# Per-layer embedding input of the final stage: transposed by block-ordered loads and a VectorE 32x32 transpose instead of TensorE transposes through PSUM

A Trainium2 kernel in raw Bass, reviewed for correctness before it was run.

## The reference

~~~python
import math
import jax, jax.numpy as jnp
from jax import lax
import numpy as np
D_MODEL = 1024
BATCH = 1
SEQ = 2048
DEPTH = 1
PLE_DIM = 256
RWKV_HEADS = 8
RWKV_HEAD_DIM = 64
RWKV_WIDTH = RWKV_HEADS * RWKV_HEAD_DIM
DECAY_LORA = 64
AAA_LORA = 64
MV_LORA = 32
GATE_LORA = 128
LNX_EPS = 64e-5
SWA_Q_HEADS = 8
SWA_KV_HEADS = 2
SWA_HEAD_DIM = 64
SWA_GROUP = SWA_Q_HEADS // SWA_KV_HEADS
SWA_WIDTH = SWA_Q_HEADS * SWA_HEAD_DIM
SWA_KV_WIDTH = SWA_KV_HEADS * SWA_HEAD_DIM
WINDOW = 128
BLOCK = 128
ATTN_SCALE = 1.0 / math.sqrt(SWA_HEAD_DIM)
REL_BUCKETS = 32
REL_MAX_DIST = 128
MIX_WIDTH = RWKV_WIDTH + SWA_WIDTH
D_FF = 4 * D_MODEL
NORM_EPS = 1e-6
RWKV_COLS = 3 * RWKV_WIDTH + DECAY_LORA + AAA_LORA + GATE_LORA
SWA_COLS = SWA_WIDTH + 2 * SWA_KV_WIDTH
IN_COLS = RWKV_COLS + SWA_COLS
kernel_name = "hymba_rwkv7_swa_sink_hybrid"
def rms_norm(x, g):
    xf = x.astype(jnp.float32)
    y = xf * lax.rsqrt(jnp.mean(xf * xf, axis=-1, keepdims=True) + NORM_EPS)
    return (y * g.astype(jnp.float32)).astype(x.dtype)
def token_shift(z, mu):
    prev = jnp.concatenate([jnp.zeros_like(z[:, :1]), z[:, :-1]], axis=1)
    return z + (prev - z) * mu
def t5_causal_bucket(dist):
    max_exact = REL_BUCKETS // 2
    n = jnp.maximum(dist, 0)
    nf = jnp.maximum(n, 1).astype(jnp.float32)
    large = max_exact + (jnp.log(nf / max_exact) / math.log(REL_MAX_DIST / max_exact)
                         * (REL_BUCKETS - max_exact)).astype(jnp.int32)
    large = jnp.minimum(large, REL_BUCKETS - 1)
    return jnp.where(n < max_exact, n, large)
def rwkv7_scan(r, decay, k, v, kk, a):
    def step(state, inp):
        r_t, w_t, k_t, v_t, kk_t, a_t = inp
        sa = jnp.einsum('bhvk,bhk->bhv', state, -kk_t)
        state = (state * w_t[:, :, None, :]
                 + sa[..., None] * (kk_t * a_t)[:, :, None, :]
                 + v_t[..., None] * k_t[:, :, None, :])
        y = jnp.einsum('bhvk,bhk->bhv', state, r_t)
        return state, y
    B, S, H, N = r.shape
    xs = tuple(jnp.swapaxes(t, 0, 1) for t in (r, decay, k, v, kk, a))
    s0 = jnp.zeros((B, H, N, N), jnp.float32)
    _, y = lax.scan(step, s0, xs)
    return jnp.swapaxes(y, 0, 1)
def swa_sink_attention(q, k, v, sinks, rel_bias):
    B, S = q.shape[0], q.shape[1]
    nb = S // BLOCK
    f32 = jnp.float32
    qb = q.astype(f32).reshape(B, nb, BLOCK, SWA_KV_HEADS, SWA_GROUP, SWA_HEAD_DIM)
    kb = k.astype(f32).reshape(B, nb, BLOCK, SWA_KV_HEADS, SWA_HEAD_DIM)
    vb = v.astype(f32).reshape(B, nb, BLOCK, SWA_KV_HEADS, SWA_HEAD_DIM)
    def with_prev(t):
        prev = jnp.concatenate([jnp.zeros_like(t[:, :1]), t[:, :-1]], axis=1)
        return jnp.concatenate([prev, t], axis=2)
    kw, vw = with_prev(kb), with_prev(vb)
    qi = jnp.arange(BLOCK)[:, None] + BLOCK
    ki = jnp.arange(2 * BLOCK)[None, :]
    dist = qi - ki
    blk = jnp.arange(nb)[:, None, None]
    valid = (dist >= 0) & (dist < WINDOW) & (blk * BLOCK + ki[None] - BLOCK >= 0)
    bias = rel_bias.astype(f32)[t5_causal_bucket(dist)]
    bias = jnp.transpose(bias, (2, 0, 1)).reshape(SWA_KV_HEADS, SWA_GROUP, BLOCK, 2 * BLOCK)
    logits = jnp.einsum('bnqhgd,bnkhd->bnhgqk', qb, kw) * ATTN_SCALE + bias
    logits = jnp.where(valid[None, :, None, None], logits, -jnp.inf)
    sink = sinks.astype(f32).reshape(SWA_KV_HEADS, SWA_GROUP)[None, None, :, :, None, None]
    m = jnp.maximum(jnp.max(logits, axis=-1, keepdims=True), sink)
    e = jnp.exp(logits - m)
    probs = e / (jnp.sum(e, axis=-1, keepdims=True) + jnp.exp(sink - m))
    out = jnp.einsum('bnhgqk,bnkhd->bnqhgd', probs, vw)
    return out.reshape(B, S, SWA_WIDTH).astype(q.dtype)
def setup_inputs(seed: int = 0) -> dict:
    key = jax.random.key(seed)
    ks = iter(jax.random.split(key, 40))
    f32 = jnp.float32
    def nrm(shape, scale):
        return jax.random.normal(next(ks), shape, f32) * scale
    def gain(shape):
        return 1.0 + nrm(shape, 0.05)
    L, Lm1 = DEPTH, DEPTH - 1
    return {
        "x": nrm((BATCH, SEQ, D_MODEL), 1.0),
        "p": nrm((DEPTH, BATCH, SEQ, PLE_DIM), 1.0),
        "norm_mix_g": gain((L, D_MODEL)),
        "w_in": nrm((L, D_MODEL, IN_COLS), D_MODEL ** -0.5),
        "mu_shift": jax.random.uniform(next(ks), (L, RWKV_COLS), f32),
        "w0": jax.random.uniform(next(ks), (L, RWKV_WIDTH), f32, -5.0, 0.0),
        "w_up": nrm((L, DECAY_LORA, RWKV_WIDTH), 0.1),
        "a0": nrm((L, RWKV_WIDTH), 0.1),
        "a_up": nrm((L, AAA_LORA, RWKV_WIDTH), 0.5 * AAA_LORA ** -0.5),
        "g_up": nrm((L, GATE_LORA, RWKV_WIDTH), GATE_LORA ** -0.5),
        "vres_down": nrm((Lm1, D_MODEL, MV_LORA), D_MODEL ** -0.5),
        "mu_vres": jax.random.uniform(next(ks), (Lm1, MV_LORA), f32),
        "v0": 1.0 + nrm((Lm1, RWKV_WIDTH), 0.1),
        "vres_up": nrm((Lm1, MV_LORA, RWKV_WIDTH), 0.5 * MV_LORA ** -0.5),
        "k_k": 0.85 + nrm((L, RWKV_WIDTH), 0.05),
        "k_a": 1.0 + nrm((L, RWKV_WIDTH), 0.05),
        "r_k": nrm((L, RWKV_HEADS, RWKV_HEAD_DIM), 0.1),
        "lnx_g": gain((L, RWKV_WIDTH)),
        "lnx_b": nrm((L, RWKV_WIDTH), 0.01),
        "sinks": nrm((L, SWA_Q_HEADS), 1.0),
        "rel_bias": nrm((REL_BUCKETS, SWA_Q_HEADS), 0.5),
        "w_out": nrm((L, MIX_WIDTH, D_MODEL), MIX_WIDTH ** -0.5),
        "norm_mlp_g": gain((L, D_MODEL)),
        "w_ff_up": nrm((L, D_MODEL, D_FF), D_MODEL ** -0.5),
        "w_ff_down": nrm((L, D_FF, D_MODEL), D_FF ** -0.5),
        "ple_proj": nrm((L, PLE_DIM, D_MODEL), PLE_DIM ** -0.5),
        "ple_norm_g": gain((L, D_MODEL)),
        "ple_gate": nrm((L, D_MODEL, D_MODEL), D_MODEL ** -0.5),
        "final_norm_g": gain((D_MODEL,)),
    }
def reference(x, p, norm_mix_g, w_in, mu_shift, w0, w_up, a0, a_up, g_up,
              vres_down, mu_vres, v0, vres_up, k_k, k_a, r_k, lnx_g, lnx_b,
              sinks, rel_bias, w_out, norm_mlp_g, w_ff_up, w_ff_down,
              ple_proj, ple_norm_g, ple_gate, final_norm_g):
    f32 = jnp.float32
    B, S = x.shape[0], x.shape[1]
    H, N = RWKV_HEADS, RWKV_HEAD_DIM
    v_first = None
    for i in range(DEPTH):
        h = rms_norm(x, norm_mix_g[i])
        w_cols = w_in[i]
        if i > 0:
            w_cols = jnp.concatenate([w_cols, vres_down[i - 1]], axis=1)
        z = h @ w_cols
        zs = token_shift(z[..., :RWKV_COLS].astype(f32), mu_shift[i].astype(f32))
        o = np.cumsum([RWKV_WIDTH, RWKV_WIDTH, RWKV_WIDTH, DECAY_LORA, AAA_LORA])
        r, k, v = zs[..., :o[0]], zs[..., o[0]:o[1]], zs[..., o[1]:o[2]]
        xw, xa, xg = zs[..., o[2]:o[3]], zs[..., o[3]:o[4]], zs[..., o[4]:]
        w = -jax.nn.softplus(-(w0[i].astype(f32) + jnp.tanh(xw) @ w_up[i].astype(f32))) - 0.5
        decay = jnp.exp(-jnp.exp(w))
        if i == 0:
            v_first = v
        else:
            zv = token_shift(z[..., IN_COLS:].astype(f32), mu_vres[i - 1].astype(f32))
            v = v + (v_first - v) * jax.nn.sigmoid(v0[i - 1].astype(f32) + zv @ vres_up[i - 1].astype(f32))
        a = jax.nn.sigmoid(a0[i].astype(f32) + xa @ a_up[i].astype(f32))
        g = jax.nn.sigmoid(xg) @ g_up[i].astype(f32)
        kk = (k * k_k[i].astype(f32)).reshape(B, S, H, N)
        kk = kk / jnp.maximum(jnp.linalg.norm(kk, axis=-1, keepdims=True), 1e-12)
        k = k * (1.0 + (a - 1.0) * k_a[i].astype(f32))
        rh, kh, vh = r.reshape(B, S, H, N), k.reshape(B, S, H, N), v.reshape(B, S, H, N)
        y = rwkv7_scan(rh, decay.reshape(B, S, H, N), kh, vh, kk, a.reshape(B, S, H, N))
        ym = jnp.mean(y, axis=-1, keepdims=True)
        yv = jnp.mean(jnp.square(y - ym), axis=-1, keepdims=True)
        y = ((y - ym) * lax.rsqrt(yv + LNX_EPS)).reshape(B, S, RWKV_WIDTH)
        y = (y * lnx_g[i].astype(f32) + lnx_b[i].astype(f32)).reshape(B, S, H, N)
        y = y + jnp.sum(rh * kh * r_k[i].astype(f32), axis=-1, keepdims=True) * vh
        rwkv_out = (y.reshape(B, S, RWKV_WIDTH) * g).astype(x.dtype)
        zq = z[..., RWKV_COLS:RWKV_COLS + SWA_WIDTH].reshape(B, S, SWA_Q_HEADS, SWA_HEAD_DIM)
        zk = z[..., RWKV_COLS + SWA_WIDTH:RWKV_COLS + SWA_WIDTH + SWA_KV_WIDTH].reshape(B, S, SWA_KV_HEADS, SWA_HEAD_DIM)
        zvv = z[..., RWKV_COLS + SWA_WIDTH + SWA_KV_WIDTH:IN_COLS].reshape(B, S, SWA_KV_HEADS, SWA_HEAD_DIM)
        swa_out = swa_sink_attention(zq, zk, zvv, sinks[i], rel_bias)
        x = x + jnp.concatenate([rwkv_out, swa_out], axis=-1) @ w_out[i]
        u = rms_norm(x, norm_mlp_g[i])
        x = x + jnp.square(jax.nn.relu(u @ w_ff_up[i])) @ w_ff_down[i]
        e = rms_norm(p[i] @ ple_proj[i], ple_norm_g[i])
        x = x + e * jax.nn.sigmoid(x @ ple_gate[i])
    return rms_norm(x, final_norm_g)
_drawn_inputs = setup_inputs
def setup_inputs(seed=0):
    import zlib
    import numpy as np
    out = dict(_drawn_inputs(seed))
    spreads = {}
    factors = {'w_up': 3.183,
     'a0': 3.799,
     'k_k': 14.715,
     'k_a': 2.73,
     'lnx_g': 3.455,
     'lnx_b': 30.276,
     'sinks': 8.0,
     'ple_norm_g': 3.36,
     'rel_bias': 3.228}
    for name, (base, spread) in spreads.items():
        noise = np.random.default_rng([zlib.crc32(name.encode()), seed]).standard_normal(out[name].shape)
        drawn = base * np.exp(spread * noise) if base else spread * noise
        out[name] = __import__('jax').numpy.asarray(drawn.astype(out[name].dtype))
    for name, factor in factors.items():
        out[name] = (out[name] * factor).astype(out[name].dtype)
    return out
~~~

## The kernel before

This version passed the check below.

Parts that the change does not touch are left out, as marked.

~~~python
from contextlib import ExitStack
import numpy as np
import concourse.bass as bass
from concourse import mybir
F32 = mybir.dt.float32
F32R = mybir.dt.float32r
ALU = mybir.AluOpType
ACT = mybir.ActivationFunctionType
AX = mybir.AxisListType
P = 128
SEQ, D, PLE, FF = 2048, 1024, 256, 4096
DK = D // P
TILES = SEQ // P
HEADS, HD = 8, 64
RW = HEADS * HD
PAIRS = RW // P
RWT = 14
ZT = 20
CH = 64
BUCKETS = 32
PADC = P
DECAY = float(np.exp(-0.5))
NEG = -1e30
NORM_EPS, LNX_EPS = 1e-6, 64e-5
EXT = 3 * P
HG, HGD = 4, FF // 4
TBK = 512
BLOCKS = SEQ // TBK
TPB = TBK // P
SUB = 32
LEVELS = 5
PV = {}
# ... lines 33 to 37 left out
NPV = _at
CC = {}
# ... lines 40 to 44 left out
NCC = _at
def shape_constants():
# ... lines 47 to 60 left out
    put("chunk_start", np.tile(np.arange(P) % CH != 0, (P, 1)))
# ... lines 62 to 93 left out
NORM_PE = upto("turn", 4)
NORM_DVE = [f"{s}{j}" for j in range(TPB) for s in ("inv", "xn")] + upto("lo", DK)
NORM_ACT = [f"{s}{j}" for j in range(TPB) for s in ("ss", "rms")] + upto("hi", DK)
PROJ_PE = upto("z", ZT)
PROJ_ACT = upto("copy", ZT)
PROJ_DVE = [f"{s}{f}" for f in range(RWT) for s in ("first", "diff", "zs", "keep")]
MIX_PE = (["lora", "gate", "norm", "spread", "bonus", "beta", "alpha", "kappa"] + upto("score", 4) + ["av", "keys", "att0", "mz0", "mz1",
           "mz2", "turn0", "mz3", "pv0", "att1", "mz4", "q", "b", "turn1", "pv1", "uw",
           "sa0", "grow0", "sa1", "grow1", "y_in", "y", "out"])
MIX_ACT = ["tanh", "sig_g", "kk_sq", "sw", "av", "nrm", "kk_wide", "p_inc", "p_inv", "p_exc", "gate", "beta_t", "avt", "vk",
# ... lines 104 to 107 left out
MIX_DVE = (["cum", "ascale", "kk_max", "kk_inv", "v_t", "kk", "alpha", "beta", "rk", "kappa", "ends", "rho", "yb", "alpha_t", "kappa_t"]
           + upto("mask", 4) + ["init", "up0", "m0"] + logits_of(0) + level_of(1) + level_of(2) + probs_of(0) + level_of(3)
           + level_of(4) + logits_of(1) + [f"z{LEVELS}", "inv_t", "inv", "q"] + probs_of(1)
           + ["b", "wT", "sa0", "grow0", "state0", "sa1", "grow1", "state1", "y_sum", "y_mean", "y", "y_var", "y_inv", "y_norm", "rw"])
MIX_POOL = ["kk_raw", "cumx", "kmod", "kka", "xt64", "y_sq", "rw_yb", "rw_gate"]
MIX_STEPS = 26
def per_group(step, tail):
    out = []
    for g in range(HG):
        out += step(g, "up") + (tail if g == HG - 1 else []) + step(g, "down")
    return out
FIN_PE = (each("out", 2, 4) + upto("turn", DK)
          + per_group(lambda g, s: [f"up{g}_{i}" for i in range(8)] if s == "up" else [f"down{g}_{n}_{j}" for n in range(2) for j in range(4)],
                      ["pt"])
          + each("ple", 2, 4) + upto("xt", DK) + each("gate", 2, 4))
FIN_PE.insert(FIN_PE.index("up0_0") + 1, "inv_row")
for _turned, _last in (("turn0", "out1_3"), ("xt0", "ple1_3")):
    FIN_PE.remove(_turned)
    FIN_PE.insert(FIN_PE.index(_last), _turned)
FIN_ACT = (upto("ss0_", 4) + upto("ss1_", 3) + upto("hi", 4) + ["ss1_3"] + [f"hi{k}" for k in range(4, DK)] + ["rms", "inv_row"]
           + per_group(lambda g, s: [f"{s}{g}_{i}" for i in range(8) for s in ("square", "exact")] if s == "up" else [], upto("p_hi", 2))
           + each("e_copy", 2, 4)[:-1] + ["x2_hi0", "e_copy1_3"] + [f"x2_hi{k}" for k in range(1, DK)] + [f"{s}{j}" for s in ("ess", "erms") for j in range(4)]
           + each("sig", 2, 4))
FIN_DVE = (each("out_add", 2, 4) + upto("lo", 4) + ["ss"] + [f"lo{k}" for k in range(4, DK)] + ["inv"]
           + per_group(lambda g, s: [f"{s}{g}_{i}" for i in range(8) for s in ("relu", "h_lo")] if s == "up"
                       else [f"down_add{g}_{n}_{j}" for n in range(2) for j in range(4)], upto("p_lo", 2))
           + upto("x2_lo", DK) + [f"{s}{j}" for j in range(4) for s in ("einv", "e_norm")]
           + [f"{s}{n}_{j}" for n in range(2) for j in range(4) for s in ("gmul", "x_add")])
END_ACT = upto("sum0_", 4) + ["sum1_0", "rms0"] + [f"{s}{j - (s == 'left')}" for j in range(1, 4) for s in ("sum1_", "rms", "left")] + ["left3"]
END_DVE = upto("gained", 4) + ["rest"] + [f"{s}{j}" for j in range(4) for s in ("inv", "right")]
LAST_ACT = upto("fss", 4) + upto("frms", 4)
LAST_DVE = [f"{s}{j}" for j in range(4) for s in ("finv", "fout")]
FIN_CHUNKS = 8 + HG * 16 + 2 + 8
BESIDE_PROJ = (5, 5, 7, 7, 7, 8, 9, 11, 13, 14, 16, 18, 19, 21, 24, 26, 27, 27, 28, 29, 30, 30, 30, 30, 32, 33, 34, 35, 36, 39, 40, 41,
               41, 43, 44, 45, 46, 48, 53, 55, 57, 59, 60, 62, 64, 65, 68, 69, 70, 70, 73, 73, 75, 76, 78, 79, 79, 81, 81, 82, 83, 84,
               85, 86, 86, 87, 88, 89, 89, 89, 89, 89, 89, 89, 89, 89, 91, 92, 93, 93, 95, 96, 97, 99, 99, 100, 101, 101, 103, 105,
               106, 107, 109, 111, 112, 113, 114, 115, 116, 116, 117, 118, 119, 119)
BESIDE_FIN = (1, 2, 3, 4, 4, 6, 6, 8, 12, 13, 14, 17, 19, 21, 24, 26, 27, 29, 30, 31, 32, 33, 33, 34, 36, 38, 38, 39, 41, 42, 42, 44,
# ... lines 146 to 172 left out
STAGES = {}
# ... lines 174 to 177 left out
def finish_layer(nc, x, p, mixT, out, params, consts, ple_g, final_g, w_out, w_up, w_down, w_ple, w_gate, first_block):
# ... lines 179 to 181 left out
    with ExitStack() as ctx:
        sb = lambda n, s, d=F32: ctx.enter_context(nc.sbuf_tensor(n, s, d))
        sem = lambda n: ctx.enter_context(nc.semaphore(n))
        ps = ctx.enter_context(nc.psum_tensor("ps", [P, 8, 512], F32))
        par, con = sb("par", [P, NPV]), sb("con", [P, NCC])
        raw = raw_f[:, :, :, :].rearrange("p s k f -> p (s k f)").rearrange("p (r c) -> p r c", r=4)
        w_hi, w_lo = sb("w_hi", [P, 2, 1024], F32R), sb("w_lo", [P, 2, 1024], F32R)
        act_hi, act_lo = sb("act_hi", [P, DK, TBK], F32R), sb("act_lo", [P, DK, TBK], F32R)
        h_hi, h_lo = sb("h_hi", [P, DK, TBK], F32R), sb("h_lo", [P, DK, TBK], F32R)
        e, xr = stage_f, sb("x", [P, TPB, D])
        inv_row = e[:, 0, 0:TBK]
        tmp = sb("tmp", [P, 2, 512])
        line = sb("line", [P, 2 * (TBK + 4)])
        zraw = line[:, :].rearrange("p (a t) -> p a t", a=2)
        pin, gain = line[:, 0:D].rearrange("p (j d) -> p j d", j=TPB), line[:, 0:D]
        edge = sb("edge", [P, RWT])
        stat = sb("stat", [P, 6, TPB])
        eps, lnx_eps = sb("eps", [P, 1]), sb("lnx_eps", [P, 1])
        ones = sb("ones", [P, P])
        bias, sink = sb("bias", [P, HEADS, 2 * P]), sb("sink", [P, HEADS])
        lora, gup = sb("lora", [P, RW]), sb("gup", [P, RW])
        ln = sb("ln", [P, 2, PAIRS])
        omka = sb("omka", [P, PAIRS])
        zs = sb("zs", [P, RWT, P])
        qT, kvT = sb("qT", [P, PAIRS, P]), sb("kvT", [P, 2, 2 * P])
        work = sb("work", [P, 7, RW])
        four = lambda i: work[:, i, :].rearrange("p (f t) -> p f t", f=PAIRS)
# ... lines 209 to 265 left out
        CONSTS = 7
        proj_chunk = lambda b, f: b * ZT + f
        fin_chunk = lambda b, i: BLOCKS * ZT + b * FIN_CHUNKS + i
        LAST_CHUNK = fin_chunk(BLOCKS - 1, FIN_CHUNKS - 1)
# ... lines 270 to 289 left out
        with nc.Block() as block:
            @block.sync
            def _(sp):
# ... lines 293 to 302 left out
                def load_x_tiles(b):
                    for j in range(TPB) if b else (0, 2):
                        if b:
                            sp.wait_ge(*norm_dve.done(b - 1, f"xn{j}"))
                        sp.dma_start(xr[:, j, :], x[b * TBK + j * P:b * TBK + (j + 1) * P, :]).then_inc(x_tile_in[j], 16)
                def stored_z(t):
                    for s in range(2):
                        sp.wait_ge(z_stored[s], 16 * (ZT // 2) * (t // TPB + 1))
                def load_qkv(t):
                    stored_z(t)
# ... lines 313 to 321 left out
                def load_v(t):
                    stored_z(t)
                    for i in range(P // SUB):
                        cols = slice(PADC + t * P + i * SUB, PADC + t * P + (i + 1) * SUB)
                        sp.dma_start(kappa_t[sub32(i), :].rearrange("d (b t) -> d b t", t=SUB),
                                     zT[8:12, :, cols].rearrange("f (b d) t -> d (f b) t", d=SUB)).then_inc(v_in, 16)
                def load_h(b):
                    sp.wait_ge(rw_stored, 16 * TPB * (b + 1))
                    sp.wait_ge(att_stored, 16 * TPB * (b + 1))
                    sp.wait_ge(*(fin_pe.done(b - 1, f"down{HG - 1}_1_3") if b else proj_pe.done(2, f"z{ZT - 1}")))
                    sp.dma_start(h_lo[:, :, :].bitcast(F32), mixT[:, :, b * TBK:(b + 1) * TBK].rearrange("k p t -> p k t")).then_inc(h_in, 16)
                def norm(b):
                    load_x_tiles(b)
# ... lines 335 to 339 left out
                def proj(b):
                    for f in range(ZT):
# ... lines 342 to 345 left out
                        sp.wait_ge(*(proj_dve.done(b, f"zs{f}") if f < RWT else proj_act.done(b, f"copy{f}")))
                        sp.dma_start(zT[f, :, PADC + b * TBK:PADC + (b + 1) * TBK], tmp[:, f % 2, :]).then_inc(z_stored[f % 2], 16)
                        if b == BLOCKS - 1 and f == 15:
                            load_h(0)
# ... lines 350 to 376 left out
                def fin(b):
# ... lines 378 to 382 left out
                    for i in range(8):
                        chunk()
                        yield
                        if i == 0:
                            if b:
                                sp.wait_ge(*fin_dve.done(b - 1, "x_add1_3"))
                            else:
                                sp.wait_ge(*norm_dve.done(BLOCKS - 1, "xn3"))
                            sp.dma_start(xr[:, :, :], x[b * TBK:(b + 1) * TBK, :].rearrange("(j p) d -> p j d", p=P)).then_inc(x_in, 16)
                        if i == 5:
                            if b:
                                store_out(b - 1)
                            else:
                                sp.wait_ge(*proj_dve.done(BLOCKS - 1, f"keep{RWT - 1}"))
                            sp.dma_start(pin, p[b * TBK:(b + 1) * TBK, :].rearrange("(j p) d -> p j d", p=P)).then_inc(p_in, 16)
                        yield
                    for r in range(4):
                        yield
                    for g in range(HG):
                        for i in range(8):
                            chunk()
                            yield
                            yield
                        if g == HG - 1:
                            yield
                        for i in range(8):
                            chunk()
                            yield
                            if g == HG - 1 and i == 0:
                                sp.wait_ge(*fin_pe.done(b, "pt"))
                                load_gain(ple_g)
                            yield
                    for i in range(2):
                        chunk()
                        yield
                        yield
                    for r in range(4):
                        yield
                    for i in range(8):
                        chunk()
                        yield
                        if i == 0 and b < BLOCKS - 1:
                            load_h(b + 1)
                        if i == 3:
                            sp.wait_ge(*fin_dve.done(b, "e_norm3"))
                            load_gain(final_g)
                        yield
                def load_gain(of):
                    sp.dma_start(gain, of.broadcast_to([P, D])).then_inc(gain_in, 16)
                def store_out(b):
                    for j in range(TPB):
                        if b < BLOCKS - 1:
                            sp.wait_ge(*last_dve.done(b, f"fout{j}"))
                        else:
                            sp.wait_ge(*end_act.done(0, f"left{j}"))
                            sp.wait_ge(*end_dve.done(0, f"right{j}"))
                        sp.dma_start(out[b * TBK + j * P:b * TBK + (j + 1) * P, :], e[:, j, :]).then_inc(out_stored, 16)
                whole_program(norm, proj, mix, fin)
                store_out(BLOCKS - 1)
                sp.wait_ge(out_stored, 16 * TPB * BLOCKS)
            @block.gpsimd
            def _(pool):
                G = nc.gpsimd
# ... lines 446 to 453 left out
                def mix(t):
                    r, k = zs[:, 0:4, :], zs[:, 4:8, :]
                    for step in range(MIX_STEPS):
# ... lines 457 to 461 left out
                        if step == 2:
                            pool.wait_ge(*mix_dve.done(t, "cum"))
                            G.tensor_tensor(four(SW), four(CUM), four(SW), ALU.subtract).then_inc(mix_pool.mark("cumx"), 1)
                            pool.wait_ge(*mix_dve.done(t, "ascale"))
                            G.tensor_tensor(four(KM), k, four(KM), ALU.mult).then_inc(mix_pool.mark("kmod"), 1)
# ... lines 467 to 509 left out
            def _(pe):
                T = nc.tensor
                used = 0
                def begin(n):
                    nonlocal used
                    assert used == n
                    used += 1
                    pe.wait_ge(w_lo_done, n + 1)
                    return n % 2
                def norm_round(b, r):
                    if r == 0:
                        for j in range(TPB):
                            pe.wait_ge(*norm_dve.done(b, f"xn{j}"))
                    else:
                        pe.wait_ge(*norm_dve.done(b, f"lo{2 * r - 1}"))
                    for k in (2 * r, 2 * r + 1):
                        for j in range(TPB):
# ... lines 527 to 764 left out
                def fin(b):
                    done = lambda marks, step: pe.wait_ge(*marks.done(b, step))
                    at = 0
                    def chunk():
# ... lines 769 to 771 left out
                    def by_tokens(s, hi, lo, k0, j, first, final, name, opens):
# ... lines 773 to 780 left out
                        if final:
                            mm.then_inc(fin_pe.mark(name), 1)
                    def turn(name, low, k):
                        if k >= 4:
                            done(fin_dve, f"{low}{(0, 1, 2, 4)[k - 4]}")
                        for j in range(4):
                            mm = T.transpose(ps[:, turn_bank(k), j * P:(j + 1) * P], xr[:, j, k * P:(k + 1) * P], ident)
                        mm.then_inc(fin_pe.mark(f"{name}{k}"), 1)
                    for n in range(2):
                        for c in range(4):
                            s = chunk()
                            if n == 0:
                                pe.wait_ge(*h_dve.done(b, f"lo{c}"))
                            for j in range(4):
                                if c == 0:
                                    if n:
                                        done(fin_dve, f"out_add0_{j}")
                                    elif b:
                                        pe.wait_ge(*fin_act.done(b - 1, f"sig1_{j}"))
                                    else:
                                        pe.wait_ge(*(proj_act.done(BLOCKS - 1, f"copy{ZT - 2 + j}") if j < 2 else
                                                     norm_dve.done(BLOCKS - 1, f"lo{DK - 1}")))
                                if n == 1 and c == 3 and j == 3:
# ... lines 804 to 808 left out
                    def up_half(s, g, i, half):
# ... lines 810 to 819 left out
                        if half:
                            mm.then_inc(fin_pe.mark(f"up{g}_{i}"), 1)
                    for r in range(4):
                        if r < 2:
# ... lines 824 to 835 left out
                    for g in range(HG):
                        for i in range(8):
# ... lines 838 to 843 left out
                                done(fin_dve, f"relu{g}_{i - 4}")
                            if g or i:
                                up_half(s, g, i, 0)
                            yield
                            up_half(s, g, i, 1)
                            if g == 0 and i == 0:
                                done(fin_dve, "inv")
                                for j in range(4):
                                    mm = T.transpose(ps[:, 2, j * P:(j + 1) * P], stat[:, 1, j:j + 1].broadcast_to([P, P]), ident)
                                mm.then_inc(fin_pe.mark("inv_row"), 1)
                            yield
                        if g == HG - 1:
                            pe.wait_ge(p_in, 16 * (b + 1))
                            done(fin_dve, f"relu{g}_4")
                            done(fin_dve, f"relu{g}_5")
                            for k in range(2):
                                for j in range(4):
                                    mm = T.transpose(ps[:, k, j * P:(j + 1) * P], pin[:, j, k * P:(k + 1) * P], ident)
                            mm.then_inc(fin_pe.mark("pt"), 1)
                            yield
                        for n in range(2):
                            for c in range(4):
                                s = chunk()
                                if n == 0:
                                    done(fin_dve, f"h_lo{g}_{2 * c + 1}")
                                for j in range(4):
                                    if c == 0:
                                        if n:
                                            done(fin_dve, f"down_add{g}_0_{j}")
                                        elif g == HG - 1 and j < 2:
                                            done(fin_dve, f"p_lo{j}")
                                        else:
                                            done(fin_dve, f"relu{g}_{last_up(g, j)}")
                                    by_tokens(s, h_hi, h_lo, 2 * c, j, c == 0, c == 3, f"down{g}_{n}_{j}", j == 0)
                                    if j % 2:
                                        yield
                    for n in range(2):
                        s = chunk()
                        if n == 0:
                            done(fin_dve, "p_lo1")
                        for j in range(4):
                            done(*((fin_act, f"e_copy0_{j}") if n else (fin_dve, f"down_add{HG - 1}_1_{j}")))
                            if n and j == 3:
                                done(fin_act, "e_copy1_0")
                                turn("xt", "x2_lo", 0)
                            by_tokens(s, act_hi, act_lo, 6, j, True, True, f"ple{n}_{j}", j == 0)
                            if j % 2:
                                yield
                    for r in range(4):
                        if r < 2:
                            for k in (2 * r, 2 * r + 1) if r else (1,):
                                done(fin_act, f"e_copy1_{k}")
# ... lines 896 to 919 left out
            def _(act):
                S = nc.scalar
                def high(n, freed=None):
# ... lines 923 to 927 left out
                    elif n >= 2:
                        act.wait_ge(w_used, n)
                    S.activation(w_hi[:, n % 2, :], raw[:, n % 4, :], ACT.Copy).then_inc(w_hi_done, 1)
                def norm_sums(b, j):
                    act.wait_ge(x_tile_in[j], 16 * (b + 1))
# ... lines 933 to 938 left out
                def norm_high(b, r):
                    act.wait_ge(*norm_pe.done(b, f"turn{r}"))
                    for k in (2 * r, 2 * r + 1):
                        S.activation(hT[b % 2][0][:, k, :], ps[:, norm_bank(b, k), :], ACT.Copy, scale=gain_of[0][:, k:k + 1]).then_inc(
                            norm_act.mark(f"hi{k}"), 1)
                def split_mix(b, c):
                    if c == 0:
                        act.wait_ge(h_in, 16 * (b + 1))
                    S.activation(h_hi[:, 2 * c:2 * c + 2, :], h_lo[:, 2 * c:2 * c + 2, :].bitcast(F32), ACT.Copy).then_inc(h_act.mark(f"hi{c}"), 1)
                def norm(b):
                    act.wait_ge(set_up, 2)
# ... lines 950 to 957 left out
                def bias_rows(f):
                    if f == 1:
                        act.wait_ge(ext_ps, 1)
                        S.activation(ext, ps[0:HEADS, M0, 0:EXT], ACT.Copy).then_inc(ext_sb, 1)
                        act.wait_ge(ext_sb, 1)
                        act.dma_start(bass.AP(skew, 0, [[P * EXT, HEADS], [1, EXT]]), ext).then_inc(row_st, 16)
# ... lines 964 to 999 left out
                def mix(t):
# ... lines 1001 to 1013 left out
                    for step in range(MIX_STEPS):
# ... lines 1015 to 1028 left out
                        if step == 2:
                            after(mix_dve, "kk_inv")
                            S.activation(alpha_t[:, :].rearrange("p (h d) -> p h d", h=HEADS), over(knorm[:, :], HD), ACT.Copy).then_inc(
                                mix_act.mark("kk_wide"), 1)
                            after(mix_dve, "cum")
# ... lines 1034 to 1045 left out
                        if step == 8:
# ... lines 1047 to 1049 left out
                            else:
                                after(mix_pe, "keys")
                                S.activation(vk[:, 1, :], pv_ps[:, 0:P], ACT.Copy)
                                S.activation(vk[:, 0, :], pv_ps[:, P:2 * P], ACT.Copy).then_inc(mix_act.mark("vk"), 1)
                        if step in (9, 13):
                            exps(step // 13)
# ... lines 1056 to 1064 left out
                def fin(b):
# ... lines 1066 to 1071 left out
                    def sums(n, j):
                        done(fin_dve, f"out_add{n}_{j}")
                        if n or j:
                            done(fin_act, f"ss{(4 * n + j - 1) // 4}_{(j - 1) % 4}")
                        S.activation(tmp[:, 0, :], xr[:, j, n * 512:(n + 1) * 512], ACT.Square, accum_out=stat[:, 4 + n, j:j + 1]).then_inc(
                            fin_act.mark(f"ss{n}_{j}"), 1)
                    for i in range(8):
# ... lines 1079 to 1092 left out
                    for r in range(4):
# ... lines 1094 to 1097 left out
                        for k in (2 * r, 2 * r + 1):
                            done(fin_pe, f"turn{k}")
                            S.activation(act_hi[:, k, :], ps[:, turn_bank(k), :], ACT.Copy, scale=gain_of[1][:, k:k + 1]).then_inc(fin_act.mark(f"hi{k}"), 1)
                        yield
                    done(fin_dve, "ss")
                    S.activation(stat[:, 5, :], stat[:, 4, :], ACT.Sqrt, scale=1.0 / D, bias=eps[:, 0:1]).then_inc(fin_act.mark("rms"), 1)
                    for g in range(HG):
                        for i in range(8):
                            if g or i:
                                chunk()
                            yield
                            if g == 0 and i == 0:
                                done(fin_pe, "inv_row")
                                if b:
                                    act.wait_ge(out_stored, 16 * TPB * b)
                                S.activation(inv_row, ps[:, 2, :], ACT.Copy).then_inc(fin_act.mark("inv_row"), 1)
                            done(fin_dve, f"relu{g}_{i}")
                            S.activation(h_hi[:, i, :], tmp[:, i % 2, :], ACT.Square).then_inc(fin_act.mark(f"square{g}_{i}"), 1)
                            S.activation(tmp[:, i % 2, :], tmp[:, i % 2, :], ACT.Square).then_inc(fin_act.mark(f"exact{g}_{i}"), 1)
                            yield
                        if g == HG - 1:
                            done(fin_pe, "pt")
                            for k in range(2):
                                S.activation(act_hi[:, 6 + k, :], ps[:, k, :], ACT.Copy).then_inc(fin_act.mark(f"p_hi{k}"), 1)
                            yield
                        for i in range(8):
                            chunk()
                            yield
                            yield
                    def x2_high(k):
                        done(fin_pe, f"xt{k}")
                        S.activation(act_hi[:, k, :], ps[:, turn_bank(k), :], ACT.Copy).then_inc(fin_act.mark(f"x2_hi{k}"), 1)
                    for n in range(2):
                        chunk()
                        yield
                        for j in range(4):
                            if n and j == 3:
                                x2_high(0)
                            done(fin_pe, f"ple{n}_{j}")
                            S.activation(e[:, j, n * 512:(n + 1) * 512], ps[:, j, :], ACT.Copy).then_inc(fin_act.mark(f"e_copy{n}_{j}"), 1)
                        yield
                    for r in range(4):
# ... lines 1140 to 1144 left out
                    for i in range(8):
# ... lines 1146 to 1162 left out
                        if i % 4 == 3:
                            n = i // 4
                            for j in range(4):
                                done(fin_pe, f"gate{n}_{j}")
                                if n or j >= 2:
                                    done(fin_dve, f"gmul{n if j >= 2 else n - 1}_{(j + 2) % 4}")
                                S.activation(tmp[:, j % 2, :], ps[:, j, :], ACT.Sigmoid).then_inc(fin_act.mark(f"sig{n}_{j}"), 1)
                        yield
                junk = tmp[:, :, :].rearrange("p a t -> p (a t)")
# ... lines 1172 to 1175 left out
                def end_left(j):
                    act.wait_ge(*end_dve.done(0, f"inv{j}"))
                    act.wait_ge(*end_dve.done(0, f"gained{j}"))
                    S.activation(e[:, j, 0:512], xr[:, j, 0:512], ACT.Copy, scale=stat[:, 3, j:j + 1]).then_inc(end_act.mark(f"left{j}"), 1)
                def last_sum(b, j, to):
                    act.wait_ge(*fin_dve.done(b, f"x_add1_{j}"))
# ... lines 1182 to 1217 left out
            def _(dve):
                V = nc.vector
                def low(n):
                    if n > LAST_CHUNK:
                        return
                    dve.wait_ge(w_hi_done, n + 1)
                    V.tensor_tensor(w_lo[:, n % 2, :], raw[:, n % 4, :], w_hi[:, n % 2, :].bitcast(F32), ALU.subtract).then_inc(w_lo_done, 1)
                def norm_scale(b, j):
                    dve.wait_ge(*norm_act.done(b, f"rms{j}"))
# ... lines 1227 to 1279 left out
                def mix(t):
# ... lines 1281 to 1330 left out
                    for step in range(MIX_STEPS):
# ... lines 1332 to 1446 left out
                        if step == 21:
# ... lines 1448 to 1452 left out
                            V.tensor_tensor(y.rearrange("p (f a v) -> p f a v", a=2, v=HD), y_ps,
                                            ysum[:, :].rearrange("p (f a) -> p f a", a=2).unsqueeze(3).broadcast_to([P, PAIRS, 2, HD]),
                                            ALU.subtract).then_inc(mix_dve.mark("y"), 1)
                        if step == 22:
                            after(mix_pool, "y_sq")
# ... lines 1458 to 1470 left out
                def fin(b):
# ... lines 1472 to 1492 left out
                    for r in range(4):
# ... lines 1494 to 1496 left out
                        for k in (2 * r, 2 * r + 1):
                            done(fin_act, f"hi{k}")
                            V.scalar_tensor_tensor(act_lo[:, k, :], ps[:, turn_bank(k), :], gain_of[1][:, k:k + 1], act_hi[:, k, :].bitcast(F32),
                                                   ALU.mult, ALU.subtract).then_inc(fin_dve.mark(f"lo{k}"), 1)
                        yield
                    done(fin_act, "rms")
                    V.reciprocal(stat[:, 1, :], stat[:, 5, :]).then_inc(fin_dve.mark("inv"), 1)
                    for g in range(HG):
                        for i in range(8):
                            chunk()
                            yield
                            if g == 0 and i == 0:
                                done(fin_act, "inv_row")
                            done(fin_pe, f"up{g}_{i}")
                            V.scalar_tensor_tensor(tmp[:, i % 2, :], ps[:, up_bank(g, i), :], 0.0, inv_row, ALU.max, ALU.mult).then_inc(
                                fin_dve.mark(f"relu{g}_{i}"), 1)
                            done(fin_act, f"exact{g}_{i}")
                            V.tensor_tensor(h_lo[:, i, :], tmp[:, i % 2, :], h_hi[:, i, :].bitcast(F32), ALU.subtract).then_inc(
                                fin_dve.mark(f"h_lo{g}_{i}"), 1)
                            yield
                        if g == HG - 1:
                            for k in range(2):
                                done(fin_act, f"p_hi{k}")
                                V.tensor_tensor(act_lo[:, 6 + k, :], ps[:, k, :], act_hi[:, 6 + k, :].bitcast(F32), ALU.subtract).then_inc(
                                    fin_dve.mark(f"p_lo{k}"), 1)
                            yield
                        for n in range(2):
                            for c in range(4):
                                chunk()
                                yield
                                if c == 3:
                                    for j in range(4):
                                        done(fin_pe, f"down{g}_{n}_{j}")
                                        V.tensor_tensor(xr[:, j, half(n)], ps[:, j, :], xr[:, j, half(n)], ALU.add).then_inc(
                                            fin_dve.mark(f"down_add{g}_{n}_{j}"), 1)
                                yield
                    for n in range(2):
                        chunk()
                        yield
                        yield
                    for r in range(4):
                        for k in (2 * r, 2 * r + 1):
                            done(fin_act, f"x2_hi{k}")
                            V.tensor_tensor(act_lo[:, k, :], ps[:, turn_bank(k), :], act_hi[:, k, :].bitcast(F32), ALU.subtract).then_inc(
                                fin_dve.mark(f"x2_lo{k}"), 1)
                        yield
                    for i in range(8):
                        chunk()
                        yield
                        if i == 1:
                            dve.wait_ge(gain_in, 16 * (2 * b + 1))
                            for j in range(4):
                                done(fin_act, f"erms{j}")
                                V.reciprocal(stat[:, 2, j:j + 1], stat[:, 2, j:j + 1]).then_inc(fin_dve.mark(f"einv{j}"), 1)
                                done(fin_dve, f"einv{j}")
                                V.scalar_tensor_tensor(e[:, j, :], e[:, j, :], stat[:, 2, j:j + 1], gain, ALU.mult, ALU.mult).then_inc(
                                    fin_dve.mark(f"e_norm{j}"), 1)
                        if b < BLOCKS - 1 and i in (4, 5):
                            split_mix(b + 1, 2 * (i - 4))
                            split_mix(b + 1, 2 * (i - 4) + 1)
                        if b == BLOCKS - 1 and i == 5:
                            dve.wait_ge(gain_in, 16 * (2 * b + 2))
                            for j in range(4):
                                done(fin_dve, f"x_add0_{j}")
                                V.tensor_tensor(xr[:, j, 0:512], e[:, j, 0:512], gain[:, 0:512], ALU.mult).then_inc(end_dve.mark(f"gained{j}"), 1)
                        if b == BLOCKS - 1 and i == 6:
                            dve.wait_ge(*end_act.done(0, "sum0_3"))
                            V.tensor_scalar(stat[:, 5, :], stat[:, 3, :], 1.0 / D, NORM_EPS, ALU.mult, ALU.add).then_inc(end_dve.mark("rest"), 1)
                        if i % 4 == 3:
                            n = i // 4
                            for j in range(4):
                                done(fin_act, f"sig{n}_{j}")
                                done(fin_dve, f"e_norm{j}")
                                V.tensor_tensor(e[:, j, half(n)], tmp[:, j % 2, :], e[:, j, half(n)], ALU.mult).then_inc(fin_dve.mark(f"gmul{n}_{j}"), 1)
                                done(fin_dve, f"gmul{n}_{j}")
                                V.tensor_tensor(e[:, j, half(n)], e[:, j, half(n)], xr[:, j, half(n)], ALU.add).then_inc(fin_dve.mark(f"x_add{n}_{j}"), 1)
                        yield
                def last_scale(b, j):
# ... lines 1575 to 1577 left out
                    dve.wait_ge(*last_dve.done(b, f"finv{j}"))
                    V.scalar_tensor_tensor(e[:, j, :], e[:, j, :], stat[:, 3, j:j + 1], gain, ALU.mult, ALU.mult).then_inc(
                        last_dve.mark(f"fout{j}"), 1)
                V.memset(att_mem[BUCKETS:BUCKETS + 1, 2 * EXT:2 * EXT + HEADS], 1.0).then_inc(relb_one, 1)
# ... lines 1582 to 1587 left out
                for j in range(TPB):
                    dve.wait_ge(*end_act.done(0, f"rms{j}"))
                    V.reciprocal(stat[:, 3, j:j + 1], stat[:, 3, j:j + 1]).then_inc(end_dve.mark(f"inv{j}"), 1)
                    dve.wait_ge(*end_dve.done(0, f"inv{j}"))
                    V.scalar_tensor_tensor(e[:, j, 512:], e[:, j, 512:], stat[:, 3, j:j + 1], gain[:, 512:], ALU.mult, ALU.mult).then_inc(
                        end_dve.mark(f"right{j}"), 1)
def pack(inputs):
# ... lines 1595 to 1619 left out
def build(nc, t, out):
    zT = nc.dram_tensor("zT", [ZT, P, PADC + SEQ], F32, kind="Internal")
    mixT = nc.dram_tensor("mixT", [2 * PAIRS, P, SEQ], F32, kind="Internal")
    skew = nc.dram_tensor("skew", [HEADS * P * EXT + P], F32, kind="Internal")
    norm_and_project(nc, t["x"], t["w_in"], t["params"], t["consts"], zT, t["onehot"], t["rel_bias"], skew)
    with ExitStack() as ctx:
        first_block = (ctx.enter_context(nc.sbuf_tensor("wraw_f", [P, 2, 4, 512], F32)),
                       ctx.enter_context(nc.sbuf_tensor("stage_f", [P, 4, D], F32)),
                       [ctx.enter_context(nc.semaphore(f"raw_in{s}_f")) for s in range(2)],
                       ctx.enter_context(nc.semaphore("first_mix_in_f")))
# ... lines 1630 to 1633 left out
def kernel(**inputs):
# ... lines 1635 to 1638 left out
    t = {k[3:]: nc.dram_tensor(k, v.shape, mybir.dt.from_np(v.dtype), kind="ExternalInput").ap() for k, v in arrays.items()}
    out = nc.dram_tensor("out_y", (SEQ, D), F32, kind="ExternalOutput").ap()
# ... lines 1641 to 1644 left out
~~~

## The change

The change takes the transposes of `p` off TensorE and out of PSUM banks 0 and 1. Eight DMAs per block lay `p` into `pin` as 32x32 blocks already in their final block positions, so that one VectorE block transpose into `tmp` yields the channel-major layout. ScalarE and VectorE then split `tmp` into the high and low parts in `act_hi[:, 6:8]` and `act_lo[:, 6:8]`, each with one wide instruction. The last group's down matmuls can start without waiting for the `p` split.

~~~diff
--- before.py
+++ after.py
@@ -117,21 +117,21 @@
         out += step(g, "up") + (tail if g == HG - 1 else []) + step(g, "down")
     return out
 FIN_PE = (each("out", 2, 4) + upto("turn", DK)
           + per_group(lambda g, s: [f"up{g}_{i}" for i in range(8)] if s == "up" else [f"down{g}_{n}_{j}" for n in range(2) for j in range(4)],
-                      ["pt"])
+                      [])
           + each("ple", 2, 4) + upto("xt", DK) + each("gate", 2, 4))
 FIN_PE.insert(FIN_PE.index("up0_0") + 1, "inv_row")
 for _turned, _last in (("turn0", "out1_3"), ("xt0", "ple1_3")):
     FIN_PE.remove(_turned)
     FIN_PE.insert(FIN_PE.index(_last), _turned)
 FIN_ACT = (upto("ss0_", 4) + upto("ss1_", 3) + upto("hi", 4) + ["ss1_3"] + [f"hi{k}" for k in range(4, DK)] + ["rms", "inv_row"]
-           + per_group(lambda g, s: [f"{s}{g}_{i}" for i in range(8) for s in ("square", "exact")] if s == "up" else [], upto("p_hi", 2))
+           + per_group(lambda g, s: [f"{s}{g}_{i}" for i in range(8) for s in ("square", "exact")] if s == "up" else [], ["p_hi"])
            + each("e_copy", 2, 4)[:-1] + ["x2_hi0", "e_copy1_3"] + [f"x2_hi{k}" for k in range(1, DK)] + [f"{s}{j}" for s in ("ess", "erms") for j in range(4)]
            + each("sig", 2, 4))
 FIN_DVE = (each("out_add", 2, 4) + upto("lo", 4) + ["ss"] + [f"lo{k}" for k in range(4, DK)] + ["inv"]
            + per_group(lambda g, s: [f"{s}{g}_{i}" for i in range(8) for s in ("relu", "h_lo")] if s == "up"
-                       else [f"down_add{g}_{n}_{j}" for n in range(2) for j in range(4)], upto("p_lo", 2))
+                       else [f"down_add{g}_{n}_{j}" for n in range(2) for j in range(4)], ["p_turn", "p_lo"])
            + upto("x2_lo", DK) + [f"{s}{j}" for j in range(4) for s in ("einv", "e_norm")]
            + [f"{s}{n}_{j}" for n in range(2) for j in range(4) for s in ("gmul", "x_add")])
 END_ACT = upto("sum0_", 4) + ["sum1_0", "rms0"] + [f"{s}{j - (s == 'left')}" for j in range(1, 4) for s in ("sum1_", "rms", "left")] + ["left3"]
 END_DVE = upto("gained", 4) + ["rest"] + [f"{s}{j}" for j in range(4) for s in ("inv", "right")]
@@ -192,9 +192,9 @@
         inv_row = e[:, 0, 0:TBK]
         tmp = sb("tmp", [P, 2, 512])
         line = sb("line", [P, 2 * (TBK + 4)])
         zraw = line[:, :].rearrange("p (a t) -> p a t", a=2)
-        pin, gain = line[:, 0:D].rearrange("p (j d) -> p j d", j=TPB), line[:, 0:D]
+        pin, gain = line[:, 0:D].rearrange("p (k t) -> p k t", k=2), line[:, 0:D]
         edge = sb("edge", [P, RWT])
         stat = sb("stat", [P, 6, TPB])
         eps, lnx_eps = sb("eps", [P, 1]), sb("lnx_eps", [P, 1])
         ones = sb("ones", [P, P])
@@ -393,9 +393,9 @@
                             if b:
                                 store_out(b - 1)
                             else:
                                 sp.wait_ge(*proj_dve.done(BLOCKS - 1, f"keep{RWT - 1}"))
-                            sp.dma_start(pin, p[b * TBK:(b + 1) * TBK, :].rearrange("(j p) d -> p j d", p=P)).then_inc(p_in, 16)
+                            load_p(b)
                         yield
                     for r in range(4):
                         yield
                     for g in range(HG):
@@ -408,9 +408,9 @@
                         for i in range(8):
                             chunk()
                             yield
                             if g == HG - 1 and i == 0:
-                                sp.wait_ge(*fin_pe.done(b, "pt"))
+                                sp.wait_ge(*fin_dve.done(b, "p_turn"))
                                 load_gain(ple_g)
                             yield
                     for i in range(2):
                         chunk()
@@ -426,8 +426,14 @@
                         if i == 3:
                             sp.wait_ge(*fin_dve.done(b, "e_norm3"))
                             load_gain(final_g)
                         yield
+                def load_p(b):
+                    for i in range(P // SUB):
+                        for k in range(2):
+                            cols = slice(k * P + i * SUB, k * P + (i + 1) * SUB)
+                            sp.dma_start(pin[sub32(i), k, :].rearrange("t (b d) -> t b d", d=SUB),
+                                         p[b * TBK:(b + 1) * TBK, cols].rearrange("(b t) d -> t b d", t=SUB)).then_inc(p_in, 16)
                 def load_gain(of):
                     sp.dma_start(gain, of.broadcast_to([P, D])).then_inc(gain_in, 16)
                 def store_out(b):
                     for j in range(TPB):
@@ -852,15 +858,8 @@
                                     mm = T.transpose(ps[:, 2, j * P:(j + 1) * P], stat[:, 1, j:j + 1].broadcast_to([P, P]), ident)
                                 mm.then_inc(fin_pe.mark("inv_row"), 1)
                             yield
                         if g == HG - 1:
-                            pe.wait_ge(p_in, 16 * (b + 1))
-                            done(fin_dve, f"relu{g}_4")
-                            done(fin_dve, f"relu{g}_5")
-                            for k in range(2):
-                                for j in range(4):
-                                    mm = T.transpose(ps[:, k, j * P:(j + 1) * P], pin[:, j, k * P:(k + 1) * P], ident)
-                            mm.then_inc(fin_pe.mark("pt"), 1)
                             yield
                         for n in range(2):
                             for c in range(4):
                                 s = chunk()
@@ -869,19 +868,17 @@
                                 for j in range(4):
                                     if c == 0:
                                         if n:
                                             done(fin_dve, f"down_add{g}_0_{j}")
-                                        elif g == HG - 1 and j < 2:
-                                            done(fin_dve, f"p_lo{j}")
                                         else:
                                             done(fin_dve, f"relu{g}_{last_up(g, j)}")
                                     by_tokens(s, h_hi, h_lo, 2 * c, j, c == 0, c == 3, f"down{g}_{n}_{j}", j == 0)
                                     if j % 2:
                                         yield
                     for n in range(2):
                         s = chunk()
                         if n == 0:
-                            done(fin_dve, "p_lo1")
+                            done(fin_dve, "p_lo")
                         for j in range(4):
                             done(*((fin_act, f"e_copy0_{j}") if n else (fin_dve, f"down_add{HG - 1}_1_{j}")))
                             if n and j == 3:
                                 done(fin_act, "e_copy1_0")
@@ -1115,15 +1112,16 @@
                             S.activation(h_hi[:, i, :], tmp[:, i % 2, :], ACT.Square).then_inc(fin_act.mark(f"square{g}_{i}"), 1)
                             S.activation(tmp[:, i % 2, :], tmp[:, i % 2, :], ACT.Square).then_inc(fin_act.mark(f"exact{g}_{i}"), 1)
                             yield
                         if g == HG - 1:
-                            done(fin_pe, "pt")
-                            for k in range(2):
-                                S.activation(act_hi[:, 6 + k, :], ps[:, k, :], ACT.Copy).then_inc(fin_act.mark(f"p_hi{k}"), 1)
                             yield
                         for i in range(8):
                             chunk()
                             yield
+                            if g == HG - 1 and i == 0:
+                                done(fin_pe, f"up{g}_7")
+                                done(fin_dve, "p_turn")
+                                S.activation(act_hi[:, 6:8, :], tmp[:, :, :], ACT.Copy).then_inc(fin_act.mark("p_hi"), 1)
                             yield
                     def x2_high(k):
                         done(fin_pe, f"xt{k}")
                         S.activation(act_hi[:, k, :], ps[:, turn_bank(k), :], ACT.Copy).then_inc(fin_act.mark(f"x2_hi{k}"), 1)
@@ -1514,17 +1512,21 @@
                             V.tensor_tensor(h_lo[:, i, :], tmp[:, i % 2, :], h_hi[:, i, :].bitcast(F32), ALU.subtract).then_inc(
                                 fin_dve.mark(f"h_lo{g}_{i}"), 1)
                             yield
                         if g == HG - 1:
-                            for k in range(2):
-                                done(fin_act, f"p_hi{k}")
-                                V.tensor_tensor(act_lo[:, 6 + k, :], ps[:, k, :], act_hi[:, 6 + k, :].bitcast(F32), ALU.subtract).then_inc(
-                                    fin_dve.mark(f"p_lo{k}"), 1)
+                            dve.wait_ge(p_in, 16 * 2 * (P // SUB) * (b + 1))
+                            done(fin_act, f"exact{g}_7")
+                            V.transpose(tmp[:, :, :].rearrange("p k t -> p (k t)"), pin.rearrange("p k t -> p (k t)")).then_inc(
+                                fin_dve.mark("p_turn"), 1)
                             yield
                         for n in range(2):
                             for c in range(4):
                                 chunk()
                                 yield
+                                if g == HG - 1 and n == 0 and c == 1:
+                                    done(fin_act, "p_hi")
+                                    V.tensor_tensor(act_lo[:, 6:8, :], tmp[:, :, :], act_hi[:, 6:8, :].bitcast(F32), ALU.subtract).then_inc(
+                                        fin_dve.mark("p_lo"), 1)
                                 if c == 3:
                                     for j in range(4):
                                         done(fin_pe, f"down{g}_{n}_{j}")
                                         V.tensor_tensor(xr[:, j, half(n)], ps[:, j, :], xr[:, j, half(n)], ALU.add).then_inc(
~~~

## The check

The check is the build for the chip, then a run in the instruction-level simulator with its race detector on. The run must end, and the outputs must be finite and agree with the reference within bounds. The ways it can end:

A. it passes
B. a data race: two accesses to the same memory (SBUF, PSUM or DRAM) that nothing orders, a PSUM bank conflict among them
C. a semaphore race: a wait that different increments can meet, or an increment or clear that is not ordered with a wait and can change what the wait sees
D. deadlock or hang: instructions wait on each other for ever, whether the build finds the cycle, the simulator stops, or the run times out
E. NaN or inf turns up in an output or on the way
F. wrong values: finite, but they differ from the reference by more than the check allows
G. a read of memory that was never written or still holds another tile's data, or an access out of bounds
H. the build refuses the kernel: no space, an operand or instruction that the hardware rules do not allow, or a check of the builder such as low-precision accumulation
I. the chip stops the program with an error

## The review, before the run

**Layout.** `load_p` writes `pin[32i+t, k, 32b+d] = p[32b+t, 128k+32i+d]`. A transpose inside each 32x32 block gives `tmp[32i+d, k, 32b+t]`, the same element. That is `p[token, 128k+partition]`, as the old PE transposes produced. The Trainium skill's VectorE page says the DVE transposes 32x32 blocks only, which is what this needs. `load_v` already prepares blocks the same way. The eight DMAs cover 4 partition groups x 2 halves x 512 columns, so nothing is left unwritten. SBUF partitions come from dim 0, and runs are 32 contiguous floats.

**`p_in`.** Eight DMAs of 16 give 128 per block. The wait is `16 * 2 * (P // SUB) * (b + 1)` = 128(b+1), so no subset can satisfy it. Block b+1's load comes after `store_out(b)`, far behind `p_turn` of block b, so no later increment can fill the count. The old PE wait is removed.

**`line` (zraw / pin / gain).**
- Block 0 waits for `keep13`. Later blocks go through `store_out(b - 1)`, hence `fout`, the last gain reader.
- The gain load now waits for `p_turn`, the only reader of `pin`.

**`tmp`, the place that deserves the least trust.**
- Before `p_turn`, its users are relu, square/exact and h_lo of up 6 and 7. `done(fin_act, f"exact{g}_7")` covers ScalarE.
- h_lo3_7 is an earlier read on VectorE itself. That write-after-read rests on program order, as between `h_lo{g}_{i}` and `relu{g}_{i+2}` in the version that passed.
- `p_hi` waits for `p_turn`. `p_lo` waits for `p_hi`, which also closes the same-engine read-after-write on `tmp`.
- The later `sig` writes of `tmp`, and any in the norm steps after `e_copy`, follow it on ScalarE. `e_copy` waits for `ple`, and PE's `ple` waits for `p_lo`. Both readers have finished.

**`act_hi` / `act_lo` slots 6 and 7.** Group 3's up matmuls read them. `p_hi` waits for `up3_7`. VectorE passed `up3_7` in relu3_7 and reaches it again through `p_hi`. The down matmuls read only `h_hi`/`h_lo`. `ple` waits for `p_lo`, which implies `p_hi`.

**PSUM banks 0 and 1.** The old `pt` needed `relu3_4` and `relu3_5`. The down matmuls for j<2 now wait for `relu{g}_{last_up(g, j)}`, as groups 0 to 2 already do. The old waits agree with last users 4 and 5. No transpose remains between them.

**Mark order.** FIN_DVE has h_lo3_7, p_turn, p_lo, down_add3_0_0. The code marks p_lo at n=0, c=1, before the adds at c=3. FIN_ACT has exact3_7, p_hi, e_copy0_0, matching the code. `pt` leaves FIN_PE together with its mark and its visible waits.

**Deadlock.** Yield counts are unchanged on all engines. p_turn is in the tail segment, p_hi and the SP wait in the second segment of down 0, p_lo in the second segment of down 1. Every new wait points to an earlier segment. SP stalling on p_turn needs VectorE through the up-7 `chunk()`. SP has by then issued the next chunk. The wait on `x_add1_3` one chunk into the next block is equally tight and already worked.

**Operands and numerics.** The transpose is fp32 to fp32 on contiguous [128, 1024] views. `(k t)` merges because the strides are 512 and 1. A block transpose moves values unchanged, so the split is the same as before. `p_lo` subtracts the rounded `act_hi` from the exact `tmp`. The remaining doubt is a builder limit on a 1024-wide DVE transpose, or a use of `tmp` in the omitted lines.

Chances: A 87, B 4, C 1, D 2, E 0.5, F 2, G 1, H 2, I 0.5.

Forecast: A

## The result

The version failed with a data race.

~~~text
RaceCondition: Single-core race (core 0)
WRITE(tmp) without proper synchronization with prior op READ(tmp) which is DVE instruction #1196, but this WRITE is only synchronized with DVE instructions through #1195.
Prior Instruction I-26645 : DVE TensorTensor wait:S[fin_act]>=82 out=[dt.float32r@h_lo_set+3584:[[4096, 128], [1, 512]]] in=[dt.float32@tmp_set+512:[[1024, 128], [1, 512]], dt.float32@h_hi_set+3584:[[4096, 128], [1, 512]]] op=AluOpType.subtract  update:S[fin_dve]++1
Current Instruction I-26648 : DVE StreamTranspose wait:S[fin_act]>=82 out=[dt.float32@tmp_set:[[1024, 128], [1, 1024]]] in=[dt.float32@line_set:[[1032, 128], [1, 1024]]]  update:S[fin_dve]++1
~~~

## The repair

A later version passed the same check. Against the failing version:

~~~diff
--- before.py
+++ after.py
@@ -1508,19 +1508,19 @@
                             done(fin_pe, f"up{g}_{i}")
                             V.scalar_tensor_tensor(tmp[:, i % 2, :], ps[:, up_bank(g, i), :], 0.0, inv_row, ALU.max, ALU.mult).then_inc(
                                 fin_dve.mark(f"relu{g}_{i}"), 1)
                             done(fin_act, f"exact{g}_{i}")
                             V.tensor_tensor(h_lo[:, i, :], tmp[:, i % 2, :], h_hi[:, i, :].bitcast(F32), ALU.subtract).then_inc(
                                 fin_dve.mark(f"h_lo{g}_{i}"), 1)
                             yield
                         if g == HG - 1:
                             dve.wait_ge(p_in, 16 * 2 * (P // SUB) * (b + 1))
-                            done(fin_act, f"exact{g}_7")
+                            done(fin_dve, f"h_lo{g}_7")
                             V.transpose(tmp[:, :, :].rearrange("p k t -> p (k t)"), pin.rearrange("p k t -> p (k t)")).then_inc(
                                 fin_dve.mark("p_turn"), 1)
                             yield
                         for n in range(2):
                             for c in range(4):
                                 chunk()
                                 yield
                                 if g == HG - 1 and n == 0 and c == 1:
                                     done(fin_act, "p_hi")
~~~

## Why

The fault is the wait in front of the new transpose on VectorE:

`done(fin_act, f"exact{g}_7")`
`V.transpose(tmp[:, :, :].rearrange("p k t -> p (k t)"), pin.rearrange("p k t -> p (k t)"))`

The transpose writes all of `tmp`. The instruction of `fin` just before it on the same engine, `h_lo3_7`, reads `tmp[:, 1, :]`. The wait concerns ScalarE's `exact3_7` and says nothing about `h_lo3_7`.

The message can be counted out. FIN_ACT has 18 marks before the groups: 4 + 3 + 4 + 1 + 4, then `rms` and `inv_row`. Each group adds 8 x 2 = 16, so `exact3_7` is mark 18 + 64 = 82, and the report shows `S[fin_act]>=82`. That is block b = 0.

The prior instruction writes `h_lo_set+3584`, which is 7 x 512, and reads `tmp_set+512`, slot 7 % 2 = 1. It is `h_lo3_7`. The current instruction writes 1024 columns of `tmp_set` from `line_set`. It is `p_turn`.

Both instructions wait for the same value, 82. `h_lo3_7` already waited for `exact3_7`, so the second wait orders nothing new.

What the wait does prove ends one instruction too early. `exact3_7` follows `done(fin_dve, f"relu{g}_{i}")` on ScalarE, so it proves that `relu3_7` and everything before it on VectorE has completed. `relu3_7` stands directly before `h_lo3_7` in the loop body. This fits "only synchronized with DVE instructions through #1195" against a read by #1196.

The read of slot 0 by `h_lo3_6` is covered, because it precedes `relu3_7`. Only slot 1 is exposed.

The old version had no such pair here. Its tail on VectorE read PSUM and wrote `act_lo`, and did not touch `tmp`.

The repair replaces that one line with `done(fin_dve, f"h_lo{g}_7")`. The increment on `fin_dve` is attached to the subtraction itself. By the FIN_DVE list its mark in block 0 is 8 + 8 + 1 + 1 + 3 x 24 + 16 = 106, and `p_turn` is 107.

The transpose therefore starts only after the reader has completed. Dropping the wait on `exact3_7` loses nothing, since `h_lo3_7` itself waited for it. This is a real ordering, not a silenced check. It cannot deadlock, because the awaited instruction stands earlier on the same engine.

The rest of the change has no part in this failure. `load_p`, the `p_in` count, `p_hi`, `p_lo`, the removed PE transposes and the mark lists are untouched by the repair, and the repaired version passed.

One point stays open. On ScalarE, `square` reads `tmp[:, i % 2, :]` and `exact` then overwrites the same slice with no wait between, and that passed. The exact rule by which the detector accepts some same-engine pairs is not shown. That pair uses identical access patterns and this one does not, but nothing printed says that this decides it.

## On a chip

The evidence does not settle whether a chip would return wrong data. The Trainium skill's VectorE page records stale data for a same-engine read after a write with no semaphore, but this is a write after a read, which it does not measure. If the transpose's writes did reach slot 1 before the subtraction had read it, `h_lo3_7` would hold a wrong low part and the down matmuls would use it with no error.

## The review in hindsight

The review looked at the exact pair and passed it: "That write-after-read rests on program order, as between `h_lo{g}_{i}` and `relu{g}_{i+2}` in the version that passed." It assumed that the older pair had no semaphore between its ends. It has one.

Between `h_lo{g}_{i}` and `relu{g}_{i+2}`, VectorE runs `relu{g}_{i+1}` and then `done(fin_act, f"exact{g}_{i+1}")` in front of `h_lo{g}_{i+1}`. ScalarE's `exact{g}_{i+1}` waited for `relu{g}_{i+1}`, which follows `h_lo{g}_{i}`. A full round through ScalarE thus proves the older read finished. After `h_lo3_7` there is no further relu, so the transpose has no such round.

The code showed this before any run. `p_turn` waited for the same mark that `h_lo3_7` had just waited for, and the last VectorE mark that this mark implies is `relu3_7`. Elsewhere in the stage VectorE waits on its own marks, for instance `done(fin_dve, f"einv{j}")` and `done(fin_dve, f"gmul{n}_{j}")`, there for a read after a write, which was a hint that program order alone is not always relied on.

The review did name `tmp` as the place of least trust, but gave a race only 4 in 100.

## What to carry to other kernels

When a change adds a new writer of a scratch buffer, list the last readers on the writer's own engine too, and find the wait or explicit drain that proves each has completed. As proof about the writer's own engine, a wait on another engine reaches back only to the last instruction of the writer's engine that the other engine had waited for by that mark, directly or through a third engine; write down which one that is. Before accepting a same-engine hazard because an older pair passed, trace the older pair's waits, since it may be ordered by a round trip that the new pair lacks.
